# A change to a kernel

A Trainium2 kernel in raw Bass. Each change is traced through the code before it is run; then its result is given, and at the end why.

## The inputs

From the reference program:

~~~python
D_MODEL = 1024
BATCH = 1
SEQ = 256
DEPTH = 2
A_HEADS = 4
A_QK_DIM = 64
A_V_DIM = 2 * A_QK_DIM
A_QK_COLS = A_HEADS * 2 * A_QK_DIM
A_WIDTH = A_HEADS * A_V_DIM
ROPE_THETA = 500000.0
ROPE_DIM = A_QK_DIM // 4
Q_BLOCK = 128
NEG_INF = -1e30
C_WIDTH = 512
CONV_WIDTH = 3
R_HEADS = 4
R_QK_DIM = 64
R_V_DIM = 2 * R_QK_DIM
R_QK_COLS = R_HEADS * R_QK_DIM
R_WIDTH = R_HEADS * R_V_DIM
R_CHUNK = 128
RET_THETA = 10000.0
N_BRANCH = 3
BRANCH_WIDTH = 512
EPS = 1e-6
SPLIT_SIZES = (A_QK_COLS, A_QK_COLS, A_WIDTH, A_WIDTH,
               C_WIDTH, C_WIDTH, C_WIDTH, C_WIDTH,
               R_QK_COLS, R_QK_COLS, R_WIDTH, R_WIDTH,
               N_BRANCH * D_MODEL)
IN_COLS = sum(SPLIT_SIZES)
FOX_HEADS = 8
FOX_HEAD_DIM = 64
MLA_HEADS = 8
MLA_Q_RANK = 256
MLA_KV_RANK = 128
MLA_NOPE_DIM = 64
MLA_ROPE_DIM = 32
MLA_V_DIM = 64
ROPE_THETA_2 = 10000.0
DN_HEADS = 8
DN_HEAD_DIM = 64
DN_CONV_WIDTH = 4
DN_CHUNK = 64
D_FF = 2816
NORM_EPS = 1e-6
N_IN = sum(IN_WIDTHS)
def setup_inputs(seed=0):
    out = dict(first_inputs(seed))
    for name, value in second_inputs(seed + 1).items():
        if name != "x":
            out[name + "_2"] = value
    return out
def setup_inputs(seed=0):
    import zlib
    import numpy as np
    out = dict(_drawn_inputs(seed))
    spreads = {}
    factors = {'attn_lambda': 2.945,
     'attn_subln_g': 99.177,
     'final_norm_g': 124.15,
     'b_gate_2': 8.209,
     'mla_q_norm_2': 35.2,
     'ffn1_norm_2': 3.762,
     'fox_b_f_2': 41.784,
     'dn_o_norm_2': 24.822,
     'ffn2_norm_2': 3.876,
     'mix_norm_2': 3.025,
     'mla_kv_norm_2': 8.0,
     'dn_a_log_2': 2.771,
     'w_br_fox_2': 6.742}
    for name, (base, spread) in spreads.items():
        noise = np.random.default_rng([zlib.crc32(name.encode()), seed]).standard_normal(out[name].shape)
        drawn = base * np.exp(spread * noise) if base else spread * noise
        out[name] = jnp.asarray(drawn.astype(out[name].dtype))
    for name, factor in factors.items():
        out[name] = (out[name] * factor).astype(out[name].dtype)
    return out
~~~

## The kernel

This version passes the check below. Parts that the changes do not touch are left out, as marked.

~~~python
import math
from contextlib import ExitStack
import numpy as np
import concourse.bass as bass
from concourse import mybir
from concourse.alu_op_type import AluOpType as ALU
F32 = mybir.dt.float32
F32R = mybir.dt.float32r
I32 = mybir.dt.int32
ACT = mybir.ActivationFunctionType
X = mybir.AxisListType.X
P = 128
SEQ = 256
TT = SEQ // P
DM = 1024
KD = DM // P
# ... lines 17 to 22 left out
D_FF = 2816
FT = D_FF // P
FOX_H, MLA_H, DN_H, HD = 8, 8, 8, 64
M_QR, M_KVR, M_ROPE, M_QK = 256, 128, 32, 96
# ... lines 27 to 29 left out
SLOT = 2048
HIGHS = 3
DOWNS = FT // 2
HID = 8
# ... lines 34 to 54 left out
def dense(a, b):
# ... lines 56 to 169 left out
def mixed(engine, splits=()):
# ... lines 171 to 173 left out
    assert all(next(rest, None) is None for rest in left.values()), engine
    return out
LEADS2 = [("in", o) for o in DENSE_ORDER[:2]], [("dh", o) for o in DENSE_ORDER[:2]]
def ffn_leads(f):
    return [("gu", f, 0), ("gu", f, 1)]
BEFORE2 = ([s for s in boundary(("dl", 1), 0, ffn_leads(0)) if s[0] != "dl"] + ffn_steps(0)
           + boundary(("dl", 0), 1, *LEADS2))
AFTER2 = LAST_BRANCH + boundary(("wl",), 2, ffn_leads(1)) + ffn_steps(1) + quarters(("dl", 1))
def banks_of(blk, step):
# ... lines 183 to 192 stand in the diff
        return [4 + 2 * step[2]]
    if k == "dn":
        return [4, 5, 6, 7] if step[2] == 0 else []
    if k == "wo":
        return [4, 5, 6, 7] if step[1] == 0 else []
    if blk == 1:
        return {"S": [2, 3], "T": [2], "V": [3], "FT": [2], "FC": [2], "MC": [3],
# ... lines 200 to 203 left out
    return {"AT": [6, 7], "RT": [7], "RI": [4, 5], "RK": [6], "RV": [7], "RC": [4, 5], "S": [4, 5], "T": [6],
            "FT": [6], "RFT": [6], "V": [7]}.get(k, [])
def piece_of(blk, step):
# ... lines 207 to 219 left out
    if k == "gu":
        return ("gu", step[1], step[2])
# ... lines 222 to 224 left out
class Plan:
    def __init__(self, blk, before, mixed_, after):
# ... lines 227 to 231 left out
        for s in steps:
            got = []
            for b in banks_of(blk, s):
                if b == "dense":
# ... lines 236 to 248 left out
        at = {s: i for i, s in enumerate(steps)}
        first = {p: min(at[s] for s in steps if piece_of(blk, s) == p) for p in self.pieces}
        mixer = range(len(before), len(steps) - len(after))
        def placed(pieces, n, shift, since):
            to, last, haste = {}, [i - n for i in range(n)], 0.0
# ... lines 254 to 315 left out
    for n, L in enumerate(LAYERS):
# ... lines 317 to 334 left out
    cols, at = [], {}
    def add(name, a):
        a = np.asarray(a, np.float64).astype(f).reshape(P, -1)
        at[name] = (sum(c.shape[1] for c in cols), a.shape[1])
# ... lines 339 to 384 left out
def build(nc, a, out):
    stack = ExitStack()
    with stack:
        def sb(name, n, dt=F32):
            return stack.enter_context(nc.sbuf_tensor(name, [P, n], dt))
        def sb_split(name, n):
            with nc.sbuf_tensor(name, [P, n], F32) as values:
                pass
            return values, sb(name + "_low", n, F32R)
        def v(ap, **kw):
            names = list(kw)
            return ap.rearrange("p (%s) -> p %s" % (" ".join(names), " ".join(names)),
                                **{n: kw[n] for n in names[:-1]})
        const = sb("const", SHARED)
        ONCE = CONSTS.shape[1] - SHARED
        SCRATCH = 23480
        scratch = sb("scratch", SCRATCH)
        const_1 = scratch[:, SCRATCH - ONCE:SCRATCH]
        def cst(name):
            o, n = CONST_AT[name]
            return const[:, o:o + n] if o < SHARED else const_1[:, o - SHARED:o - SHARED + n]
# ... lines 406 to 416 stand in the diff
        gates = v(gates_[:, :], i=3, j=KD, n=SEQ)
        squares = v(gates_[:, 2048:4096], t=TT, n=DM)
        hid = v(gates_[:, 0:HID * SEQ], j=HID, n=SEQ)
        hid_low = v(gates_low[:, 0:HID * SEQ], j=HID, n=SEQ)
        hid_high = v(gates_low[:, 4096:4096 + HID * SEQ], j=HID, n=SEQ)
        ffn_tanh = v(gates_[:, 2048:2048 + 4 * SEQ], j=4, n=SEQ)
        ffn_gate = v(gates_[:, 3072:3072 + 4 * SEQ], j=4, n=SEQ)
        par1 = v(sb("par1", DEPTH * NP1)[:, :], l=DEPTH, n=NP1)
        par2 = v(sb("par2", DEPTH * NP2)[:, :], l=DEPTH, n=NP2)
        stat = sb("stat", 8)
        pos_tab = sb("pos_tab", TT * 64)
# ... lines 428 to 430 left out
        stat_all = sb("stat_all", 40)
        stat2 = sb("stat2", 48)
# ... lines 433 to 476 left out
        both = r.take(w=2, h=8, n=SEQ)
# ... lines 478 to 574 left out
        class Signal:
            def __init__(self, name, k1=0, k2=0, before=0, between=0):
                self.sem = stack.enter_context(nc.semaphore(name))
                self.k, self.start = (k1, k2), (before, before + DEPTH * k1 + between)
            def __call__(self, L, n):
                blk, l = L
                if self.k[blk] == 0:
                    return self.sem, self.start[blk] + n
                return self.sem, l * self.k[blk] + (self.start[blk] + n)
# ... lines 584 to 586 left out
        def filled(L, step, j=0):
            b, n = PLANS[L[0]].uses[step][j]
            return filled_[b](L, n + 1)
        def drained(L, step, j=0):
            b, n = PLANS[L[0]].uses[step][j]
            return drained_[b](L, n + 1)
        def bank_of(L, step, j=0):
            return bank[PLANS[L[0]].uses[step][j][0]]
        def fills(L, step, j=0):
            return filled_[PLANS[L[0]].uses[step][j][0]].sem
        def drains(L, step, j=0):
            return drained_[PLANS[L[0]].uses[step][j][0]].sem
        def dmas_of(blk, piece):
# ... lines 600 to 617 left out
            if blk == 0:
                start = [0, 512, 4096, 1024, 4608, 1536, 5120, 2048, 3072, 2560, 3584]
                return [("w_in", 0, KD, (start[n] if n < 11 else 5632 + 512 * (n - 11)) + 256 * h, 256, 0, 256)]
            if n == 0:
                return [("w_in_2", 0, KD, 1536, 256, 0, 256)] if h == 0 else \
                    [("w_in_2", 0, KD, 1720, 240, 0, 256), ("w_in_2", 0, KD, 4008, 16, 240, 256)]
            start = [None, 0, 512, 1024, 1960, 2472, 2984, 3496]
            return [("w_in_2", 0, KD, (start[n] if n < 8 else 4024 + 512 * (n - 8)) + 256 * h, 256, 0, 256)]
# ... lines 626 to 642 left out
        def used(L, piece):
            step = PLANS[L[0]].last[piece]
            if step[0] == "dn":
                return hid_used(L, step[1] * (DOWNS - 1) + step[2] + 1)
            if step[0] == "dl":
                return filled(L, ("dn", step[1], 0), 3) if step[3] else hid_used(L, (step[1] + 1) * (DOWNS - 1))
            if step[0] == "wo":
                return wo_used(L, step[1] + 1)
            if step[0] == "wl":
                return filled(L, ("wo", 0), 3) if step[2] else wo_used(L, 3)
            return filled(L, step)
        w_high = Signal("w_high", *(len(p.split) for p in PLANS))
        w_low = Signal("w_low", *(len(p.split) for p in PLANS))
        x_high = Signal("x_high", 4, 12)
# ... lines 657 to 662 stand in the diff
        end_ss = Signal("end_ss")
        var_done = Signal("var_done", 2, 6)
        rstd_done = Signal("rstd_done", 2, 6)
        x_normed = Signal("x_normed", 2, 6)
# ... lines 667 to 685 left out
        ffn_tanh_done = Signal("ffn_tanh_done", 0, 2 * FT)
# ... lines 687 to 823 left out
        def _(pe):
            seen = set()
            def claim(L, step, j=0):
                b, n = PLANS[L[0]].uses[step][j]
                sem, value = drained_[b](L, n)
                if value:
                    pe.wait_ge(sem, value)
                return bank[b]
# ... lines 832 to 838 left out
            def tmajor(acc, lhs, rhs, n_k):
                for k in range(n_k):
                    mm = pe.matmul(acc, lhs(k), rhs(k), start=(k == 0), stop=(k == n_k - 1))
                return mm
            def in_parts(acc, lhs, rhs, start=True, stop=True):
                pe.matmul(acc, lhs[0], rhs[0], start=start, stop=False)
                pe.matmul(acc, lhs[0], rhs[1], start=False, stop=False)
                return pe.matmul(acc, lhs[1], rhs[0], start=False, stop=stop)
            def dense_product(acc, lhs, rhs, ready=None):
                for k in range(KD):
                    if ready and k in ready:
                        pe.wait_ge(*ready[k])
                    mm = in_parts(acc, lhs(k), rhs(k), start=(k == 0), stop=(k == KD - 1))
                return mm
            def both(pair, *where):
                return tuple(t_[(slice(None),) + where] for t_ in pair)
            h_parts = h_high, h_low
# ... lines 856 to 859 left out
            def x_turned(L, m, t, h):
                acc = claim(L, ("xt", m, t, h))
# ... lines 862 to 870 left out
                mm.then_inc(fills(L, ("xt", m, t, h)), 1)
            def root_row(L, m, t):
                acc = claim(L, ("rn", m, t))
                pe.wait_ge(*rstd_done(L, 2 * m + t + 1))
                pe.matmul(acc[:, 0:P], x_rstd[:, t:t + 1].to_broadcast([P, P]), ident, start=True, stop=True)\
                  .then_inc(fills(L, ("rn", m, t)), 1)
            def keep_busy(L, m, i):
                first = ("gu", m // 2, 0)
                if i == 0:
                    arrived(L, first)
                    claim(L, first)
                w = weights_split(L, first, KD, 256)[0]
                for _ in range((7, 11)[i]):
# ... lines 884 to 890 stand in the diff
                        pe.matmul(acc, lhs(k)[0], h_high[:, k], start=(k == 0), stop=False)
                        pe.matmul(acc, lhs(k)[1], h_high[:, k], start=False, stop=False)
# ... lines 893 to 899 stand in the diff
                d(L, o, (0,))
            def d(L, o, halves_left=None):
                step = ("d", o)
                if halves_left is None:
                    halves_left = (1,) if ("dh", o) in PLANS[L[0]].halved else (0, 1)
# ... lines 905 to 907 left out
                acc = claim(L, step) if halves_left[0] == 0 else bank_of(L, step)
                w = weights_split(L, ("in", o), KD, 256)
                first = o == (DENSE_ORDER[0] if L[0] else 0)
                for i in halves_left:
                    part = slice(i * P, (i + 1) * P)
                    to = acc[:, i * 256:(i + 1) * 256]
                    if tokens_out(o, L[0]):
                        mm = dense_product(to, lambda k: both(h_parts, k, part), lambda k: both(w, k),
                                           h_ready(L, L[0], i) if first else None)
                    else:
                        mm = dense_product(to, lambda k: both(w, k, part), lambda k: both(h_parts, k))
                if halves_left[-1] == 1:
                    mm.then_inc(fills(L, step), 1)
            def branch(L, i, jp):
                step = ("br", i, jp)
                if L[0] == 0:
# ... lines 924 to 927 left out
                    else:
                        src = aT if i == 0 else rT
                        if jp == 0:
                            pe.wait_ge(*drained(L, ("FT", "diff", TT - 1) if i == 0 else ("RFT", TT - 1)))
                else:
                    src = (fox_T, mla_T, dn_T)[i]
                    if jp == 0:
                        pe.wait_ge(*drained(L, (("FT", "fox", TT - 1), ("FT", "mla", TT - 1), ("DFT", TT - 1))[i]))
                piece = ("br", i, jp // 2)
                arrived(L, piece)
                acc = claim(L, step)
# ... lines 939 to 943 left out
                mm.then_inc(fills(L, step), 1)
# ... lines 945 to 962 left out
            def wo_last(L, i, a):
# ... lines 964 to 967 left out
                if a:
                    mm.then_inc(fills(L, ("wo", 0), i), 1)
# ... lines 970 to 973 left out
            def scores(L, kind, u):
# ... lines 975 to 990 left out
                for c in range(2):
# ... lines 992 to 1003 left out
                    mm.then_inc(fills(L, ("S", kind, u), c), 1)
            def probabilities_turned(L, kind, u):
# ... lines 1006 to 1012 left out
                else:
                    pe.wait_ge(*exp_done(L, 2 * n_u + 2))
                    for c in range(2):
                        for kb in range(nk):
                            to = (c * nk + kb) * P
                            mm = turn(acc[:, to:to + P], at_sc[:, u % 2, c, kb * P:(kb + 1) * P])
                mm.then_inc(fills(L, ("T", kind, u)), 1)
            def values(L, kind, u):
# ... lines 1021 to 1037 left out
                mm.then_inc(fills(L, ("V", kind, u)), 1)
            def four_turned(L, step, src):
# ... lines 1040 to 1042 left out
                mm.then_inc(fills(L, step), 1)
# ... lines 1044 to 1046 left out
            def a_turned(L, t):
                pe.wait_ge(*roped(L, t + 1))
                for j in range(2):
# ... lines 1050 to 1052 left out
                    mm.then_inc(fills(L, ("AT", t), j), 1)
# ... lines 1054 to 1056 left out
            def r_inner(L, t):
                pe.wait_ge(*drained(L, ("RT", t)))
                for par_h in range(2):
                    acc = claim(L, ("RI", t), par_h)
# ... lines 1061 to 1064 left out
                    mm.then_inc(fills(L, ("RI", t), par_h), 1)
            def r_state_(L):
                acc = claim(L, ("RK",))
# ... lines 1068 to 1074 left out
                mm.then_inc(fills(L, ("RK",)), 1)
            def r_values(L, t):
                acc = claim(L, ("RV", t))
# ... lines 1078 to 1085 left out
                mm.then_inc(fills(L, ("RV", t)), 1)
            def r_cross_(L):
                pe.wait_ge(*drained(L, ("RK",)))
                for par_h in range(2):
                    acc = claim(L, ("RC",), par_h)
# ... lines 1091 to 1093 left out
                                       r_state[rows, hh * P:(hh + 1) * P], start=True, stop=True)
                    mm.then_inc(fills(L, ("RC",), par_h), 1)
            def r_result_turned(L, t):
                pe.wait_ge(*o_done(L, 2 + t + 1))
                four_turned(L, ("RFT", t), r_o[:, t])
# ... lines 1099 to 1114 stand in the diff
                for kk in kks:
                    j = 2 * dd + kk
                    mm = in_parts(bank_of(L, ("dn", f, 0), i)[:, :], both(hid_parts, j % HID, slice(t * P, (t + 1) * P)),
                                  both(w, kk, slice(h * 512, (h + 1) * 512)), start=(j == 0), stop=(j == FT - 1))
                return mm
            def down(L, f, dd):
                arrived(L, ("down", f, dd))
                if dd == 0:
                    for i in range(4):
                        claim(L, ("dn", f, 0), i)
                pe.wait_ge(*hid_lo_done(L, f * FT + 2 * dd + 2))
# ... lines 1126 to 1129 left out
            def down_last(L, f, i, a):
                dd = DOWNS - 2 + a
                if i == 0:
                    arrived(L, ("down", f, dd))
                    pe.wait_ge(*hid_lo_done(L, f * FT + 2 * dd + 2))
                mm = down_quarter(L, f, dd, i, (0, 1))
                if a:
                    mm.then_inc(fills(L, ("dn", f, 0), i), 1)
                elif i == 3:
                    mm.then_inc(hid_used.sem, 1)
            def fox_decays(L):
                acc = claim(L, ("FC",))
# ... lines 1142 to 1145 left out
                pe.matmul(acc[0:8, P:SEQ], log_f[:, 1], tri, start=False, stop=True)\
                  .then_inc(fills(L, ("FC",)), 1)
            def latents_turned(L, t):
                acc = claim(L, ("MC", t))
# ... lines 1150 to 1152 left out
                mm.then_inc(fills(L, ("MC", t)), 1)
            def up(L, t, i):
# ... lines 1155 to 1167 left out
                mm.then_inc(fills(L, ("u", t, i)), 1)
            def mla_turned(L, t, w, half_):
# ... lines 1170 to 1175 left out
                mm.then_inc(fills(L, step), 1)
# ... lines 1177 to 1181 left out
            def d_tokens(L, t, s):
# ... lines 1183 to 1187 left out
                mm.then_inc(fills(L, step), 1)
            def d_decays(L):
# ... lines 1190 to 1200 left out
                mm.then_inc(fills(L, ("DG",)), 1)
            def d_rows(L, t, g):
# ... lines 1203 to 1208 left out
                mm.then_inc(fills(L, ("R1", t, g)), 1)
            def d_turned(L, t, g, part):
# ... lines 1211 to 1217 left out
                mm.then_inc(fills(L, step), 1)
            def d_products(L, name, t, g):
# ... lines 1220 to 1222 left out
                for pl in range(2):
                    for chunk in chunks:
                        for par_ in range(2):
# ... lines 1226 to 1228 left out
                            if pl == 1 and chunk is chunks[1]:
                                mm.then_inc(fills(L, step, par_), 1)
# ... lines 1231 to 1235 left out
            def d_first(L, t, g):
                acc = claim(L, ("L1", t, g))
                pe.wait_ge(*inv2_done(L, 2 * t + g + 1))
                d_blocks(acc, lambda n: d_invT[:, n], lambda n: cst("ident_chunk")).then_inc(fills(L, ("L1", t, g)), 1)
            def d_y(L, t, b, g):
# ... lines 1241 to 1245 left out
                d_blocks(acc, lambda n: d_C[:, n], lambda n: d_inv[:, n]).then_inc(fills(L, ("Y", t, b, g)), 1)
            def d_z(L, t, b, g):
# ... lines 1248 to 1250 left out
                d_blocks(acc, lambda n: d_Y[:, n], lambda n: d_invT[:, n]).then_inc(fills(L, step, 0), 1)
                acc = claim(L, step, 1)
                d_blocks(acc, lambda n: d_invT[:, n], lambda n: d_Y[:, n]).then_inc(fills(L, step, 1), 1)
            def d_zt(L, t, g):
                acc = claim(L, ("ZT", t, g))
                pe.wait_ge(*drained(L, ("Y", t, 32, g)))
                d_blocks(acc, lambda n: d_Y[:, n], lambda n: d_invT[:, n]).then_inc(fills(L, ("ZT", t, g)), 1)
            def d_wt(L, t, g):
# ... lines 1259 to 1261 left out
                for n, h in enumerate(heads(g)):
                    par_, pl = n // 2, n % 2
                    for c, chunk in enumerate(chunks):
                        mm = pe.matmul(at(accs[c], pl, HD)[64 * par_:64 * par_ + 64], at(d_w, h - 4 * g, HD)[chunk],
                                       d_invT[chunk, n], start=True, stop=True)
                        if n == 3:
                            mm.then_inc(fills(L, step, c), 1)
            def d_ut(L, t, g):
# ... lines 1270 to 1274 left out
                mm.then_inc(fills(L, ("U", t, g)), 1)
            def d_x1(L, t, c):
# ... lines 1277 to 1283 left out
                for o, src in ((0, d_wT), (256, d_qT)):
                    for pr in range(4):
                        for par_ in range(2):
# ... lines 1287 to 1290 left out
                            if (o, pr) == (256, 3):
                                mm.then_inc(fills(L, ("X1", t, c), par_), 1)
            def d_x3(L, t, c):
# ... lines 1294 to 1301 left out
                mm.then_inc(fills(L, ("X3", t, c)), 1)
            def d_in(L, t):
# ... lines 1304 to 1311 left out
                mm.then_inc(fills(L, ("IN", t)), 1)
# ... lines 1313 to 1343 left out
        def _(act):
            def copy(o, i):
                return act.activation(o, i, ACT.Copy)
            def norm_sums(L, m, i):
                t, cols = i // 2, slice(512 * (i % 2), 512 * (i % 2) + 512)
                act.wait_ge(*x_ready(L, m, i))
                ins = act.activation(squares[:, t, cols], xv[:, t, cols], ACT.Square, scale=DM ** -0.5,
                                     accum_out=x_ss[:, i:i + 1])
                if (L, m) == ((1, 0), 0):
                    act.wait_ge(xe_done.sem, i + 1)
                    ins = act.activation(xe_squares[:, t, cols], xe[:, t, cols], ACT.Square, scale=DM ** -0.5,
                                         accum_out=xe_ss[:, i:i + 1])
                ins.then_inc((end_ss if m == "end" else ss_done).sem, 1)
            def norm_high(L, m, t, h):
                act.wait_ge(*(drained(L, ("rn", m, t)) if h else x_normed(L, 2 * m + t + 1)))
                part = 4 * h, 4 * h + 4, t * P, (t + 1) * P
                copy(quarter_of(h_high, *part), quarter_of(hT, *part)).then_inc(x_high.sem, 1)
            def x_times_root(L, i):
                t, cols = i // 2, slice(512 * (i % 2), 512 * (i % 2) + 512)
                act.wait_ge(xe_rstd_done.sem, t + 1)
                act.activation(xv[:, t, cols], xe[:, t, cols], ACT.Copy, scale=xe_rstd[:, t:t + 1])\
                   .then_inc(x_scaled.sem, 1)
            def split_weights(L, piece):
# ... lines 1367 to 1369 left out
                if plan.before_in_high[piece] is not None:
                    act.wait_ge(*used(L, plan.before_in_high[piece]))
                elif L != (0, 0):
                    before = LAYERS[LAYERS.index(L) - 1]
                    act.wait_ge(*used(before, PLANS[before[0]].last_in_high[plan.high[piece]]))
# ... lines 1375 to 1381 stand in the diff
                copy(h_high[:, 2 * jp:2 * jp + 2, :], merged[:, 2 * jp:2 * jp + 2, :]).then_inc(m_high.sem, 1)
            def read(L, step, o, rows=slice(0, P), n=None, j=0):
                act.wait_ge(*filled(L, step, j))
                src = bank_of(L, step, j)[rows, 0:n if n else math.prod(o.shape[1:])]
                if len(o.shape) == 3:
                    src = v(src, a=o.shape[1], b=o.shape[2])
                copy(o, src).then_inc(drains(L, step, j), 1)
            def tanh_half(L, step, n_done, done, o):
                act.wait_ge(*filled(L, step))
                act.activation(o, bank_of(L, step)[:, :], ACT.Tanh, scale=0.5).then_inc(done.sem, 1)
# ... lines 1392 to 1395 left out
            def d1(L, o):
# ... lines 1397 to 1413 left out
                elif n >= 11:
                    i, j = (n - 11) // 2, ((n - 11) % 2) * 4 + 2 * part
                    act.wait_ge(*filled(L, step))
                    act.activation(gates[:, i, j:j + 2, :], v(bank_of(L, step)[:, :], a=2, b=SEQ), ACT.Tanh,
                                   scale=0.5).then_inc(drains(L, step), 1)
            def d2(L, o):
                step, n, part = ("d", o), o // 2, o % 2
                if n == 0:
                    act.wait_ge(*filled(L, step))
                    src = v(bank_of(L, step)[:, :], a=2, b=256)
                    copy(mraw[:, :, 256:440] if part else mraw[:, :, 0:256], src[:, :, 72 * part:256])\
                        .then_inc(drains(L, step), 1)
# ... lines 1426 to 1433 left out
                elif n < 7:
# ... lines 1435 to 1444 left out
                    ins.then_inc(drains(L, step), 1)
# ... lines 1446 to 1449 left out
                else:
# ... lines 1451 to 1457 left out
                    for jj in range(2):
                        col = 8 * i + j + jj
                        ins = act.activation(gates[:, i, j + jj, :], bank_of(L, step)[:, jj * SEQ:(jj + 1) * SEQ],
                                             ACT.Tanh, scale=0.5,
                                             bias=par_(L, "b_gate_2", 24, PAR2)[:, col:col + 1])
                    ins.then_inc(drains(L, step), 1)
            def conv_tanh(L, i):
# ... lines 1465 to 1468 left out
                act.activation(th2[:, i % 2], conv_y[:, s, 2 * part:2 * part + 2].rearrange("p a b -> p (a b)"),
                               ACT.Tanh, scale=0.5).then_inc(ctanh_done.sem, 1)
            def scores(L, kind, u):
                qb, pair_, n_u = u // 4, u % 4, u + 8 * (kind == "fox")
                n = (qb + 1) * P
                scale = M_QK ** -0.5 if kind == "mla" else HD ** -0.5
                act.wait_ge(*bias_done(L, n_u + 1))
                for c in range(2):
                    act.activation(at_sc[:, u % 2, c, 0:n], at_sc[:, u % 2, c, 0:n], ACT.Exp,
                                   bias=at_bias[:, u % 2, c:c + 1], scale=scale,
# ... lines 1479 to 1486 left out
                read(L, ("V", kind, u), at_o[:, u // 4, (u % 4) * P:(u % 4 + 1) * P])
            def result(L, kind, qb):
                dst = {"diff": aT, "fox": fox_T, "mla": mla_T}[kind]
                read(L, ("FT", kind, qb), dst[:, :, qb * P:(qb + 1) * P])
            def a_turned(L, t):
# ... lines 1492 to 1501 stand in the diff
                act_chain(act, act.activation(z_log[:, :, :], z_abs[:, :, :], ACT.Exp, scale=-1.0))
                for t in range(TT):
                    ins = act.activation(beta_t[:, t], mraw[:, t, 424:432], ACT.Tanh, scale=0.5)
                act_chain(act, ins)
                act.activation(z_log[:, :, :], z_log[:, :, :], ACT.Ln, bias=cst("ones")[:, 0:1])\
                   .then_inc(zlog_done.sem, 1)
            def latent_sums(L):
                for t in range(TT):
                    act.activation(m_junk[:, t, 0:M_QR], mraw[:, t, 8:8 + M_QR], ACT.Square, scale=M_QR ** -0.5,
                                   accum_out=m_ss[:, t, 0:1])
                    ins = act.activation(m_junk[:, t, M_QR:M_QR + M_KVR], mraw[:, t, 264:392], ACT.Square, scale=M_KVR ** -0.5,
                                         accum_out=m_ss[:, t, 1:2])
                ins.then_inc(m_ss_done.sem, 1)
            def up(L, t, i):
# ... lines 1516 to 1518 left out
                else:
                    act.wait_ge(*filled(L, step))
                    src = v(bank_of(L, step)[:, :], a=4, b=P)
                    hs = slice(4 * (i - 2), 4 * (i - 2) + 4)
                    copy(v(mqk[:, 1, t], h=8, n=M_QK)[:, hs, 0:HD], src[:, :, 0:HD])
                    copy(v(mv[:, t], h=8, n=HD)[:, hs, :], src[:, :, HD:P]).then_inc(drains(L, step), 1)
            def mla_turned(L, t, w, h_):
# ... lines 1526 to 1529 left out
                copy(mqkT[0:M_QK, w, 4 * h_:4 * h_ + 4, t * P:(t + 1) * P],
                     v(bank_of(L, step)[0:M_QK, :], a=4, b=P)).then_inc(drains(L, step), 1)
# ... lines 1532 to 1538 left out
            def d_turned(L, t, g, part):
                step, u = ("DX", t, g, part), 2 * t + g
                act.wait_ge(*filled(L, step))
                acc = bank_of(L, step)
                if part == 0:
                    copy(d_kT, acc[:, 256:512])
                    copy(d_qT[:, u % 3], acc[:, 0:256]).then_inc(drains(L, step), 1)
                else:
                    copy(d_kbT, acc[:, 0:256]).then_inc(drains(L, step), 1)
            def d_w_turned(L, t, g):
# ... lines 1549 to 1551 left out
                copy(d_wT[:, (2 * t + g) % 3].rearrange("p (pl c n) -> p c pl n", pl=2, c=2),
                     bank_pair(L, step, 128).rearrange("p c (pl n) -> p c pl n", pl=2)).then_inc(drains(L, step, 0), 1)
                act.wait_ge(*drained(L, step, 0))
                act.sem_inc(drains(L, step, 1), 1)
# ... lines 1556 to 1602 left out
        def _(dve):
            def link(ins):
                dve_chain(dve, ins)
            def tt(o, i0, i1, op):
                return dve.tensor_tensor(o, i0, i1, op)
            def stt(o, i0, s, i1, op0, op1):
                return dve.scalar_tensor_tensor(o, i0, s, i1, op0, op1)
# ... lines 1610 to 1632 left out
            def norm_gain(L, m, t, h):
# ... lines 1634 to 1638 left out
                tt(hT[:, 4 * h:4 * h + 4, t * P:(t + 1) * P], v(bank_of(L, step)[:, :], a=4, b=P),
                   over(gain, P), ALU.mult).then_inc(drains(L, step), 1)
            def norm(L, m, t, h):
# ... lines 1642 to 1646 left out
                tt(part, part, again(bank_of(L, step)[:, 0:P], 4), ALU.mult)\
                    .then_inc(drains(L, step) if h else x_normed.sem, 1)
# ... lines 1649 to 1655 left out
            def split_weights(L, piece):
                plan = PLANS[L[0]]
                m = plan.n_split[piece]
                at, to = plan.slot[piece] * SLOT, plan.high[piece] * SLOT
# ... lines 1660 to 1662 left out
            def split_hidden(L, f, j):
                dve.wait_ge(*hid_hi_done(L, f * FT + j + 1))
                less_high(hid_low[:, j % HID], hid[:, j % HID], hid_high[:, j % HID]).then_inc(hid_lo_done.sem, 1)
            def split_merged(L, jp):
                dve.wait_ge(*m_high(L, jp + 1))
                two = slice(2 * jp, 2 * jp + 2)
                less_high(h_low[:, two, :], merged[:, two, :], h_high[:, two, :]).then_inc(m_low.sem, 1)
            def columns(t_, part):
                return t_[:, :, 256 * part:256 * part + 256]
            def silu2(L, step, done, th_, o):
# ... lines 1673 to 1676 left out
                stt(o, th_, 1.0, y, ALU.add, ALU.mult).then_inc(drains(L, step), 1)
                dve.wait_ge(*drained(L, step))
            def d1(L, o):
# ... lines 1680 to 1688 left out
                elif n == 8:
                    dve.wait_ge(*filled(L, step))
                    dve.wait_ge(*drained(L, ("d", 14 + part)))
                    tt(cu[:, 2 * part:2 * part + 2, :], cu[:, 2 * part:2 * part + 2, :],
                       v(bank_of(L, step)[:, :], a=2, b=SEQ), ALU.mult).then_inc(drains(L, step), 1)
# ... lines 1694 to 1704 left out
                elif n == 9:
                    dve.wait_ge(*filled(L, step))
                    tt(cy[:, 2 * part:2 * part + 2, :], cy[:, 2 * part:2 * part + 2, :],
                       v(bank_of(L, step)[:, :], a=2, b=SEQ), ALU.mult).then_inc(drains(L, step), 1)
# ... lines 1709 to 1713 left out
            def branch(L, i, jp):
# ... lines 1715 to 1719 left out
                gate = gates[:, i, 2 * jp:2 * jp + 2].rearrange("p a b -> p (a b)")
# ... lines 1721 to 1733 left out
                stt(o, gate, 1.0, bank_of(L, step)[:, :], ALU.add, ALU.mult).then_inc(drains(L, step), 1)
# ... lines 1735 to 1738 left out
            def add_to_x(L, first, i, factor):
                dve.wait_ge(*filled(L, first, i))
                cols = xv[:, i // 2, 512 * (i % 2):512 * (i % 2) + 512]
                stt(cols, bank_of(L, first, i)[:, :], factor, cols, ALU.mult, ALU.add).then_inc(drains(L, first, i), 1)
# ... lines 1743 to 1750 left out
            def scores(L, kind, u):
                qb, pair, n_u = u // 4, u % 4, u + 8 * (kind == "fox")
                n = (qb + 1) * P
                scale = M_QK ** -0.5 if kind == "mla" else HD ** -0.5
                if u >= 2:
                    dve.wait_ge(*filled(L, ("T", kind, u - 2)))
                for c in range(2):
                    dve.wait_ge(*filled(L, ("S", kind, u), c))
                    tt(at_sc[:, u % 2, c, 0:n], bank_of(L, ("S", kind, u), c)[:, 0:n],
                       cst("causal")[:, SEQ - n:SEQ], ALU.add).then_inc(drains(L, ("S", kind, u), c), 1)
# ... lines 1761 to 1777 left out
            def normed(src, rstd, groups, n, factor, done):
                link(tt(v(src, a=groups, b=n), v(src, a=groups, b=n), over(rstd, n), ALU.mult))
                tt(factor[0], src, factor[1], ALU.mult).then_inc(done.sem, 1)
            def finish(L, kind, qb):
# ... lines 1782 to 1784 left out
                else:
                    dve.wait_ge(*exp_done(L, 2 * (4 * qb + 4) + 16 * (kind == "fox")))
                    link(dve.reciprocal(at_rcp[:, qb], at_sum[:, qb]))
# ... lines 1788 to 1793 left out
            def r_inner(L, t):
                decay = v(cst("ret_decay"), hh=2, par=2, n=P)
                for p_ in range(2):
                    dve.wait_ge(*filled(L, ("RI", t), p_))
                    tt(v(inner[:, t, p_ * 256:(p_ + 1) * 256], a=2, b=P),
                       v(bank_of(L, ("RI", t), p_)[:, 0:256], a=2, b=P), decay[:, :, p_, :],
                       ALU.mult).then_inc(drains(L, ("RI", t), p_), 1)
            def r_cross_(L):
                xi = v(cst("xi"), hh=2, par=2)
                for p_ in range(2):
                    dve.wait_ge(*filled(L, ("RC",), p_))
                    tt(v(r_cross, hh=2, par=2, n=P)[:, :, p_, :], v(bank_of(L, ("RC",), p_)[:, 0:256], a=2, b=P),
                       over(xi[:, :, p_], P), ALU.mult).then_inc(drains(L, ("RC",), p_), 1)
            def r_values(L, t):
                dve.wait_ge(*filled(L, ("RV", t)))
                acc = bank_of(L, ("RV", t))[:, :]
                if t == 0:
                    dve.tensor_copy(r_o[:, 0], acc).then_inc(drains(L, ("RV", t)), 1)
                else:
                    for p_ in range(2):
                        dve.wait_ge(*drained(L, ("RC",), p_))
                    tt(r_o[:, 1], r_cross, acc, ALU.add).then_inc(drains(L, ("RV", t)), 1)
            def r_finish(L, t):
                dve.wait_ge(*drained(L, ("RV", t)))
                variance(r_o[:, t], r_sq, r_ss2[:, 4 * t:4 * t + 4], R_HEADS, R_V, 1.0 / R_V, EPS, o_var)
            def r_finish2(L, t):
                dve.wait_ge(*o_rstd(L, 2 + t + 1))
# ... lines 1821 to 1832 stand in the diff
                for t in range(TT):
                    tt(z[:, t, 0:8], mraw[:, t, 0:8], par_(L, "f_bias", 8, PAR2), ALU.add)
                    ins = tt(z[:, t, 8:16], mraw[:, t, 432:440], par_(L, "dt_bias", 8, PAR2), ALU.add)
                link(ins)
                stt(z_abs[:, :, :], z[:, :, :], -1.0, z[:, :, :], ALU.mult, ALU.max).then_inc(z_done.sem, 1)
            def small_values2(L):
                dve.wait_ge(*zlog_done(L, 1))
                stt(log_f[:, :, :], z[:, :, 0:8], 0.0, z_log[:, :, 0:8], ALU.min, ALU.subtract)
                link(stt(dgate[:, :, :], z[:, :, 8:16], 0.0, z_log[:, :, 8:16], ALU.max, ALU.add))
# ... lines 1842 to 1845 left out
            def fox_decays(L):
                dve.wait_ge(*filled(L, ("FC",)))
                dve.wait_ge(*filled(L, ("V", "mla", 7)))
                link(dve.memset(neg_c, 0.0))
                dve.tensor_scalar(neg_c[0:8], bank_of(L, ("FC",))[0:8, 0:SEQ], -1.0 / FOX_SCALE, None, ALU.mult)\
                   .then_inc(drains(L, ("FC",)), 1)
            def latents(L, t):
# ... lines 1853 to 1855 left out
                tt(cT3[:, :, t * P:(t + 1) * P], v(bank_of(L, step)[:, 0:384], a=3, b=P), over(gain, P),
                   ALU.mult).then_inc(drains(L, step), 1)
            def taps(L, i):
# ... lines 1859 to 1863 left out
                for back in (1, 2, 3):
                    for jj, j in enumerate(tiles):
                        col = (3 - back) * 12 + 4 * s + j
                        ins = stt(conv_y[:, s, j, back:SEQ], craw[:, i % 2, jj, 0:SEQ - back], w[:, col:col + 1],
                                  conv_y[:, s, j, back:SEQ], ALU.mult, ALU.add)
                    if back < 3:
                        link(ins)
                ins.then_inc(taps_done.sem, 1)
                dve.wait_ge(*taps_done(L, i + 1))
            def conv_silu2(L, i):
# ... lines 1874 to 1876 left out
                stt(y, th2[:, i % 2], 1.0, y, ALU.add, ALU.mult).then_inc(conv2_done.sem, 1)
            def d2(L, o):
                n, part = o // 2, o % 2
                if n == 7:
                    dve.wait_ge(*tanh_done(L, part + 1))
                    zc = columns(dz, part)
                    stt(zc, zc, 1.0, v(bank_of(L, ("d", o))[:, :], a=2, b=256), ALU.add, ALU.mult)\
                        .then_inc(drains(L, ("d", o)), 1)
# ... lines 1885 to 1897 left out
            def d_decays(L):
# ... lines 1899 to 1906 left out
                dve.tensor_copy(gc_rows[0:8], acc[0:8, :, 32:32 + P]).then_inc(drains(L, step), 1)
                tt(gc[:, :, 8:16], gc[:, :, 16:24], gc[:, :, 0:8], ALU.subtract).then_inc(dlt_done.sem, 1)
            def d_rows(L, t, g):
# ... lines 1910 to 1912 left out
                tt(d_decay.rearrange("p (par pl) n -> p par pl n", par=2),
                   v(bank_of(L, step)[:, 0:256], par=2, pl=2, n=CHUNK),
                   gc_.unsqueeze(3).to_broadcast([P, 2, 2, CHUNK]), ALU.subtract).then_inc(drains(L, step), 1)
# ... lines 1916 to 1923 left out
            def d_products(L, name, t, g):
# ... lines 1925 to 1931 left out
                ins.then_inc(drains(L, step, 0), 1)
                dve.wait_ge(*drained(L, step, 0))
                dve.sem_inc(drains(L, step, 1), 1)
# ... lines 1935 to 1937 left out
            def d_z(L, t, b, g):
                step = ("Z", t, b, g)
                dve.wait_ge(*filled(L, step, 1))
                tt(d_invT, d_invT, grid(bank_of(L, step, 0)), ALU.add).then_inc(drains(L, step, 0), 1)
                tt(d_inv, d_inv, grid(bank_of(L, step, 1)), ALU.add).then_inc(drains(L, step, 1), 1)
            def d_zt(L, t, g):
                dve.wait_ge(*filled(L, ("ZT", t, g)))
                tt(d_invT, d_invT, grid(bank_of(L, ("ZT", t, g))), ALU.add).then_inc(drains(L, ("ZT", t, g)), 1)
            def by_parity(t_, rows):
                return t_[rows].rearrange("p (pr par d) -> p par pr d", par=2, d=HD)
            def d_x1(L, t, c):
# ... lines 1949 to 1964 left out
                ins.then_inc(drains(L, step, 0), 1)
                dve.wait_ge(*drained(L, step, 0))
                dve.sem_inc(drains(L, step, 1), 1)
            def d_x3(L, t, c):
                link(tt(v(d_S1, a=4, b=HD), v(d_S, a=4, b=HD), over(gl[:, t, c], HD), ALU.mult))
                dve.wait_ge(*filled(L, ("X3", t, c)))
                tt(d_S, d_S1, bank_of(L, ("X3", t, c))[:, 0:256], ALU.add).then_inc(drains(L, ("X3", t, c)), 1)
                dve.wait_ge(*drained(L, ("X3", t, c)))
            def d_in(L, t):
                dve.wait_ge(*filled(L, ("IN", t)))
                dve.wait_ge(*drained(L, ("X1", t, 1)))
                tt(d_o, d_cross, bank_of(L, ("IN", t))[:, :], ALU.add).then_inc(drains(L, ("IN", t)), 1)
# ... lines 1977 to 2010 left out
            def set_up(L, i):
# ... lines 2012 to 2018 left out
                elif i == 1:
# ... lines 2020 to 2022 left out
                    dve.reduce_sum(lam_s, lam_p[:, :, :, :], X).then_inc(setup_dve.sem, 1)
# ... lines 2024 to 2075 left out
        def _(pool):
            def link(ins):
                pool_chain(pool, ins)
            def tt(o, i0, i1, op):
                return pool.tensor_tensor(o, i0, i1, op)
# ... lines 2081 to 2167 left out
            def up(L, t, i):
# ... lines 2169 to 2238 left out
~~~

## The check

Each version is built for the chip and then run in the instruction-level simulator with its race detector on. The run must end, and the outputs must be finite and agree with the reference within bounds. A version can fail by a data race, a semaphore race, a deadlock, NaN or inf, wrong values, a read of memory that it has not written, or a refusal by the build. The simulator fills memory that was never written with NaN and refuses most reads of bytes that still belong to an earlier tile. The race detector takes semaphore waits and drains, with what follows from them, as order. Queue order serves between TensorE's matmuls and transposes, except in the row-tile case below; on another engine it does not order a compute instruction's write after an earlier compute instruction's read, whatever the distance. It also counts as data races, when nothing orders them, two engines on one PSUM bank and 32-partition quadrant, reads included; two matmuls from different row tiles of one tiling mode into one bank and quadrant; and two Pool instructions in which different Q7 cores both read or both write the same 16 partitions, the cores being counted from each operand's start partition. A wait on an engine's compute instruction covers its earlier compute instructions. Most reads of SBUF or PSUM bytes last written under another tensor's name are refused, padding included.

## Change 1, to the kernel above

~~~diff
--- before.py
+++ after.py
@@ -183,10 +183,10 @@
     k = step[0]
     if k in ("d", "br"):
         return ["dense"]
+    if k == "gu":
+        return [2 * (step[2] % 2), 2 * (step[2] % 2) + 1]
     if k == "u":
         return [2 + step[2] % 2]
-    if k == "gu":
-        return ["dense"]
     if k == "xt":
         return [4 + 2 * step[2] + step[3]]
     if k == "rn":
@@ -406,11 +406,11 @@
         ident = cst("ident")
         x = sb("x", TT * DM)
         xv = v(x[:, :], t=TT, n=DM)
-        h_raw_, h_low_ = sb_split("hT", KD * SEQ)
-        hT = v(h_raw_[:, :], k=KD, n=SEQ)
+        h_raw_, h_pair_ = sb_split("hT", 2 * KD * SEQ)
+        hT = v(h_raw_[:, KD * SEQ:], k=KD, n=SEQ)
         merged = hT
-        h_low = v(h_low_[:, :], k=KD, n=SEQ)
-        h_high = v(sb("h_high", KD * SEQ, F32R)[:, :], k=KD, n=SEQ)
+        h_pair = v(h_pair_[:, :], part=2, k=KD, n=SEQ)
+        h_high, h_low = h_pair[:, 0], h_pair[:, 1]
         ring, ring_low = sb_split("ring", RING * SLOT)
         ring_high = sb("ring_high", HIGHS * SLOT, F32R)
         gates_, gates_low = sb_split("gates", 3 * KD * SEQ)
@@ -657,6 +657,7 @@
         x_low = Signal("x_low", 4, 12)
         m_high = Signal("m_high", 4, 4)
         m_low = Signal("m_low", 4, 4)
+        hid_done = Signal("hid_done", 0, 2 * FT)
         hid_hi_done = Signal("hid_hi_done", 0, 2 * FT)
         hid_lo_done = Signal("hid_lo_done", 0, 2 * FT)
         ss_done = Signal("ss_done", 4, 12)
@@ -884,7 +885,16 @@
                     pe.matmul(bank_of(L, first)[:, 0:256], w[:, 0, 0:P], w[:, 1], start=True, stop=True)
             def h_ready(L, m, t):
                 return {0: x_low(L, 4 * m + 2 * t + 1), 4: x_low(L, 4 * m + 2 * t + 2)}
+            def split_product(acc, lhs):
+                for k in range(KD):
+                    if k:
+                        pe.matmul(acc[:, SEQ:], lhs(k)[1], h_high[:, k], start=False, stop=False)
+                    mm = pe.matmul(acc[:, :], lhs(k)[0], h_pair[:, :, k], start=(k == 0), stop=(k == KD - 1))
+                    if k == 0:
+                        pe.matmul(acc[:, SEQ:], lhs(k)[1], h_high[:, k], start=False, stop=False)
+                return mm
             def first_product(acc, lhs, L, m):
+                acc = acc[:, 0:SEQ]
                 for h in range(2):
                     pe.wait_ge(*x_high(L, 4 * m + 3 + h))
                     for k in range(4 * h, 4 * h + 4):
@@ -893,7 +903,8 @@
                 for h in range(2):
                     pe.wait_ge(*x_low(L, 4 * m + 3 + h))
                     for k in range(4 * h, 4 * h + 4):
-                        pe.matmul(acc, lhs(k)[0], h_low[:, k], start=False, stop=(k == KD - 1))
+                        mm = pe.matmul(acc, lhs(k)[0], h_low[:, k], start=False, stop=(k == KD - 1))
+                return mm
             def tokens_out(o, blk):
                 return o // 2 < 7 if blk == 0 else o // 2 in (0, 3, 7)
             def d_half(L, o):
@@ -1099,16 +1110,13 @@
             def gate_up(L, f, j):
                 piece = ("gu", f, j)
                 arrived(L, piece)
-                acc = claim(L, ("gu", f, j))
                 w = weights_split(L, piece, KD, 256)
                 for s in range(2):
+                    acc = claim(L, piece, s)
                     part = slice(s * P, (s + 1) * P)
-                    to = acc[:, s * SEQ:(s + 1) * SEQ]
-                    if j == s == 0:
-                        first_product(to, lambda k: both(w, k, part), L, 2 * f)
-                    else:
-                        mm = dense_product(to, lambda k: both(w, k, part), lambda k: both(h_parts, k))
-                mm.then_inc(fills(L, ("gu", f, j)), 1)
+                    product = first_product if j == s == 0 else split_product
+                    at = (L, 2 * f) if j == s == 0 else ()
+                    product(acc, lambda k: both(w, k, part), *at).then_inc(fills(L, piece, s), 1)
             def down_quarter(L, f, dd, i, kks):
                 t, h = i // 2, i % 2
                 w = weights_split(L, ("down", f, dd), 2, DM)
@@ -1375,7 +1383,7 @@
                 at, to = plan.slot[piece] * SLOT, plan.high[piece] * SLOT
                 copy(ring_high[:, to:to + SLOT], ring[:, at:at + SLOT]).then_inc(w_high.sem, 1)
             def split_hidden(L, f, j):
-                act.wait_ge(*drained(L, ("gu", f, j)))
+                act.wait_ge(*hid_done(L, f * FT + j + 1))
                 copy(hid_high[:, j % HID], hid[:, j % HID]).then_inc(hid_hi_done.sem, 1)
             def split_merged(L, jp):
                 act.wait_ge(*summed(L, jp + 1))
@@ -1492,10 +1500,10 @@
                 read(L, ("AT", t), aqT[:, :, t * P:(t + 1) * P], j=0)
                 read(L, ("AT", t), akT[:, :, t * P:(t + 1) * P], j=1)
             def gate_up(L, f, j):
-                act.wait_ge(*filled(L, ("gu", f, j)))
+                act.wait_ge(*drained(L, ("gu", f, j), 0))
                 if j >= 4:
-                    act.wait_ge(*drained(L, ("gu", f, j - 4)))
-                act.activation(ffn_tanh[:, j % 4], bank_of(L, ("gu", f, j))[:, 0:SEQ], ACT.Tanh, scale=0.5)\
+                    act.wait_ge(*hid_done(L, f * FT + j - 3))
+                act.activation(ffn_tanh[:, j % 4], ffn_gate[:, j % 4], ACT.Tanh, scale=0.5)\
                    .then_inc(ffn_tanh_done.sem, 1)
             def small_values(L):
                 act.wait_ge(*z_done(L, 1))
@@ -1821,12 +1829,22 @@
                 normed(r_o[:, t], r_rs2[:, 4 * t:4 * t + 4], R_HEADS, R_V, (r_o[:, t], rz[:, t]), o_done)
             def gate_up(L, f, j):
                 step = ("gu", f, j)
-                acc = bank_of(L, step)
-                dve.wait_ge(*ffn_tanh_done(L, f * FT + j + 1))
-                link(stt(ffn_gate[:, j % 4], ffn_tanh[:, j % 4], 1.0, acc[:, 0:SEQ], ALU.add, ALU.mult))
+                gate, up = bank_of(L, step, 0), bank_of(L, step, 1)
+                dve.wait_ge(*filled(L, step, 0))
+                if j == 0:
+                    ins = dve.tensor_copy(ffn_gate[:, j % 4], gate[:, 0:SEQ])
+                else:
+                    ins = dve.reduce_sum(ffn_gate[:, j % 4], gate.rearrange("p (a n) -> p n a", a=2), X)
+                ins.then_inc(drains(L, step, 0), 1)
                 if j >= HID:
                     dve.wait_ge(*hid_used(L, f * (DOWNS - 1) + (j - HID) // 2 + 1))
-                tt(hid[:, j % HID], ffn_gate[:, j % 4], acc[:, SEQ:2 * SEQ], ALU.mult).then_inc(drains(L, step), 1)
+                dve.wait_ge(*filled(L, step, 1))
+                dve.reduce_sum(hid[:, j % HID], up.rearrange("p (a n) -> p n a", a=2), X)\
+                   .then_inc(drains(L, step, 1), 1)
+                dve.wait_ge(*ffn_tanh_done(L, f * FT + j + 1))
+                link(stt(ffn_gate[:, j % 4], ffn_tanh[:, j % 4], 1.0, ffn_gate[:, j % 4], ALU.add, ALU.mult))
+                dve.wait_ge(*drained(L, step, 1))
+                tt(hid[:, j % HID], ffn_gate[:, j % 4], hid[:, j % HID], ALU.mult).then_inc(hid_done.sem, 1)
             def small_values(L):
                 for o in range(2):
                     dve.wait_ge(*drained(L, ("d", o)))
~~~

### Trace

1. The hunks in order.
 - `banks_of`: "gu" moves from one "dense" bank to two, `[2 * (step[2] % 2), 2 * (step[2] % 2) + 1]`, so banks 0,1 for even j and 2,3 for odd j.
 - Buffers: `sb_split("hT", 2 * KD * SEQ)` replaces the separate `h_high`. `hT` becomes the second 2048 columns of `h_raw_`, and `h_high`, `h_low` the two halves of `h_pair_`.
 - Signals: `hid_done` is new, 22 per FFN.
 - PE: `split_product` is new, and `first_product` narrows `acc` and returns `mm`.
 - PE `gate_up`: one claim and one fill per half s.
 - ACT `split_hidden` waits on `hid_done`.
 - ACT `gate_up` reads `ffn_gate` in SBUF instead of PSUM.
 - DVE `gate_up`: two reductions out of PSUM, then the products in SBUF.

2. Space and names. 2048 + 2048 columns become 4096, so there is no growth. `sb_split` closes `values` and then opens the `_low` tensor in the same place, so `h_raw_` and `h_pair_` share bytes. `hT` covers columns 2048 to 4095, exactly where `h_pair[:, 1]` lies, so the in-place form `less_high(h_low, merged, h_high)` keeps its address. `h_high` lies in columns 0 to 2047, and no printed line writes `h_raw_` there. Names stay consistent.

3. `split_product`, KD = 8. For k=0, `lhs(0)[0]` times `h_pair[:, :, 0]` (2 x 256 = 512 moving columns) runs with start=True and fills the whole bank. Then `lhs(0)[1]` times `h_high` adds into columns 256 to 511. For k=4, the low product adds into 256 to 511 and the pair product into 0 to 511. For k=7, the pair product stops. Does a second start clear anything? There is only one start per bank, and 512 fp32 is one 2 KiB bank, which the Trainium skill's PSUM page gives as the limit. The sum of the two halves is high*high + high*low + low*high, the same three terms as `in_parts`. The arithmetic closes.

4. `first_product` at j=s=0 writes only columns 0 to 255 and puts all three terms there. DVE at j == 0 copies `gate[:, 0:SEQ]`, so columns 256 to 511 are not read. Half s=1 at j=0 uses `split_product` after the `x_low(L, 4 * m + 4)` wait, so `h_low` is whole. `keep_busy` claims bank 0 with the default index and writes columns 0 to 255. `first_product` starts afresh on the same queue. This closes.

5. PSUM hand-over. At j=0 PE fills bank 0 and then bank 1. DVE waits `filled(L, step, 0)` and reads bank 0 while PE writes bank 1: different banks. At j=2 PE claims bank 0 and waits for the drain by the reduction of j=0. Bank 1 works likewise, its reduction carrying `drains(L, step, 1)`. Each reduction has one PSUM input and an F32 SBUF output. No collision.

6. `ffn_gate`. Can DVE at j=4 overwrite slot 0 while the `tt` of j=0 still reads it? DVE first waits for the fill of j=4 in bank 0. PE claimed that bank on the drain of j=2, a DVE instruction later than the `tt` of j=0, and a wait covers earlier instructions. ACT's read of slot 0 is covered by `ffn_tanh_done` for j=0, which DVE waited on. At j=0 the bytes belong to `squares`, written by ACT before `ss_done`. The x_low wait on PE follows from that through the norm. Closed.

7. `ffn_tanh` and `hid`. ACT at j=4 waits `hid_done` at f*22 + 1, the `tt` of j=0, after the `stt` that read `ffn_tanh[:, 0]`. DVE's `hid` reduction at j=8 waits `hid_used` at f*10 + 1, that is down 0, which consumed hidden tiles 0 and 1. At j=21 the value is f*10 + 7, reached by down 6. The in-place `tt` waits `drained(L, step, 1)` for `hid` and is linked to the `stt`. `split_hidden` waits for count j+1. Closed.

8. Cycle check within one j: the gate reduction needs fill 0, ACT's tanh needs that drain, the `hid` reduction needs fill 1, `stt` needs the tanh, and `split_hidden` needs `hid_done`. ACT issues the tanh without needing fill 1. No cycle appears in the printed lines.

9. The waits that went with the removed single fill. Formerly `mm.then_inc(fills(L, ("gu", f, j)), 1)` came after both halves s=0 and s=1, so that count meant that the weight piece was fully read. Who uses it in that sense? `used(L, piece)` takes `step = PLANS[L[0]].last[piece]`. `piece_of` gives ("gu", f, j) only to that step. The special cases are "dn", "dl", "wo" and "wl", and "gu" falls to `return filled(L, step)`, where j defaults to 0. That is now the fill of the first bank, incremented by the last matmul of s=0.

10. What does PE read afterwards? `w = weights_split(L, piece, KD, 256)` is the same slot for both halves. s=1 takes `part = slice(128, 256)`, so its 24 matmuls read columns 128 to 255 of each k in the high and low copies after `fills(L, piece, 0)` has fired. For j=2: bank 0 filled, `used` satisfied, and all of s=1 into bank 1 still to read that slot.

11. Who acts on `used`? ACT's `split_weights`: `act.wait_ge(*used(L, plan.before_in_high[piece]))`, then `copy(ring_high[:, to:to + SLOT], ring[:, at:at + SLOT])` over all 2048 columns. With HIGHS = 3, a gu piece's high slot is reused soon. The write reaches the columns that s=1 is still loading as `lhs(k)[0]`. Could another wait order it? It would be ordered if ACT had already passed a wait derived from fill 1 of that j, such as `split_hidden`'s `hid_done`. That depends on the placement of splits in `Plan`, which is left out.

12. The ring slot itself has the same hazard: a new load into the slot must wait until the old piece has been read, and `used` is the printed test for that. The load lines are left out, so their exact wait is not seen. A load gated by `used` alone may write a slot while s=1 reads its low copy. Fill 0 says nothing of later matmuls. The Trainium skill's DMA page says that DMA engines do not wait on semaphores and that any wait sits on the issuing sequencer, so only that wait protects the slot.

13. Does PE's own order help? No: the writer is ACT or a DMA, and it holds only a count reached before s=1. A slot change with ample slack in simulated time would still be unordered. With 44 gu pieces per layer, a slot successor relying on fill 0 alone is very likely.

14. Weighing. The sums, the PSUM hand-over, `ffn_gate`, `ffn_tanh` and `hid` all close. What does not is `used` for gu pieces, which now reports release after half the reads. The expected result is a race between PE reads of a weight slot during s=1 and the next writer of that slot. Only unseen placement or an extra wait could hide it. The simulator may also get wrong numbers, but the race is met first.

Verdict before the run: it fails with a data race (chance of passing: 9 in 100).

### Result

The version failed with a data race.

~~~text
RaceCondition: Single-core race (core 0)
WRITE(ring) without proper synchronization with prior op READ(ring_low) which is PE instruction #3959, but this WRITE is only synchronized with PE instructions through #3957. The current op is SDMA packets on HWDGE queue of SP (qSPDynamicHW) engines 0,1,2,3,4,5,6,7,8,9,10,11,12,13,14,15 (#112 on engine 0).
Prior Instruction I-5166 :  PE Matmult out=[dt.float32@banks0_set+768:[[1024, 128], [1, 256]]] in=[dt.float32r@hT_low_set:[[4096, 128], [1, 256]], dt.float32r@ring_low_set+128:[[8192, 128], [1, 128]]] start_tensor_calc=False stop_tensor_calc=False tile_size=(128, 128) tile_position=(0, 0) 
Current Instruction I-254 :  SP DMACopy out=[dt.float32@ring_set+128:[[8192, 128], [256, 8], [1, 128]]] in=[dt.float32@in_ffn1_w_gu_2_set+3328:[[5632, 128], [720896, 8], [1, 128]]] queue=qSPDynamicHW mode=Copy oob_is_err=True cce_op=AluOpType.bypass single_packet=False ant_dge_precooked=True  update:S[weights_landed0]+=16
~~~

## Trying a fix

Steps 9 to 12 found it. PE #3959, reading `ring_low` +128 into `banks0_set+768`, is the k=0 low product of s=1. The SP write into `ring` is ordered only through #3957, the last matmul of s=0. `used` must return fill 1 for "gu".

~~~diff
--- before.py
+++ after.py
@@ -651,4 +651,6 @@
             if step[0] == "wl":
                 return filled(L, ("wo", 0), 3) if step[2] else wo_used(L, 3)
+            if step[0] == "gu":
+                return filled(L, step, 1)
             return filled(L, step)
         w_high = Signal("w_high", *(len(p.split) for p in PLANS))
~~~

Fill 1 is carried by the last matmul of s=1, so it covers every read of the slot, for the loads and for ACT's splits that use `used`. No count changes. The new risk is a deadlock: fill 1 needs the drain of bank 1 two tiles back, and a split waiting on it might stand before a tanh that DVE needs. The left-out plan decides that; the old single fill also came after both halves, so a pass is the likelier outcome. Chance of passing: 77 in 100.

The patched version passed the check.

The run confirms that `return filled(L, step, 1)` removes the reported race and that the deadlock risk did not show; the patched version was not run on a chip. The patch cures the fault. It gives up only a release between the halves, which could not be safe while s=1 still reads the piece. The guess about split placement rested on the left-out plan. No second printed place needs mending.

## Why change 1 failed

The rule is that a slot that PE reads and another engine or a DMA writes may be rewritten only after a wait that covers its last read. For a "gu" piece `used` supplies that wait. Before the change one increment on the final matmul followed both halves, so the default index was enough. The Trainium skill's overview calls unsynchronized access to the same memory a real hazard: on a chip, new weights could land before s=1 reads the old ones.

The trace in hindsight. The forecast was right. Step 9 decided it by following `return filled(L, step)` to the fill of s=0, and step 12 named the kind of writer that was reported, a load into the ring slot.

Step 10 is false in "its 24 matmuls": `split_product` issues one pair product and one low product for each of 8 k, so 16. The finding does not depend on it. Step 5 is also loose in "the reduction of j=0" for bank 0: at j == 0 that drain is carried by `dve.tensor_copy`, as step 4 says, and the hand-over is the same.

Steps 11 to 13 rested partly on left-out placement and load lines; the message settles the ring load. The ACT copy into `ring_high`, gated by the same `used`, was not reported as a failure of its own, and the patched version's `used` covers it too.

To carry over. When one completion count is split into one per half, check every reader of the old count, default indices included, for those that took it to mean that the shared operand was fully read.
